# A change to a kernel

A Trainium2 kernel in Tile. Each change is traced through the code before it is run; then its result is given, and at the end why.

## The inputs

From the reference program:

~~~python
D_MODEL = 1024
BATCH = 1
SEQ = 512
DEPTH = 1
ATTN_HEADS = 8
HEAD_DIM = 64
ATTN_WIDTH = ATTN_HEADS * HEAD_DIM
CONV_WIDTH = D_MODEL - ATTN_WIDTH
CONV_KERNEL = 31
D_FF = 2816
FFN_KERNEL = 3
BLOCK_Q = 128
IN_WIDTH = 3 * ATTN_WIDTH + 2 * CONV_WIDTH
EPS = 1e-6
Q_BLOCK = 128
DA_HEADS = 4
DA_DIM = 64
NSA_HEADS = 8
NSA_GROUPS = 2
NSA_DIM = 64
NSA_CMP_BLOCK = 32
NSA_SEL_BLOCK = 64
NSA_TOPN = 16
NSA_WINDOW = 512
NSA_CMP_HIDDEN = 256
MEM_LEN = 256
CA_HEADS = 4
CA_DIM = 128
PEER_HEADS = 8
PEER_NKEYS = 128
PEER_EXPERTS = PEER_NKEYS * PEER_NKEYS
PEER_DKEY = 256
PEER_TOPK = 16
PEER_CHUNK = 128
DA_QK = DA_HEADS * 2 * DA_DIM
DA_V = DA_HEADS * 2 * DA_DIM
NSA_Q = NSA_HEADS * NSA_DIM
NSA_KV = 6 * NSA_GROUPS * NSA_DIM
NSA_G = NSA_HEADS * 3
IN_SIZES = (DA_QK, DA_QK, DA_V, NSA_Q, NSA_KV, NSA_G, D_MODEL, D_MODEL)
IN_TOTAL = DA_QK * 2 + DA_V + NSA_Q + NSA_KV + NSA_G + 2 * D_MODEL
_drawn_inputs = setup_inputs
def setup_inputs(seed=0):
    out = dict(first_inputs(seed))
    for name, value in second_inputs(seed + 1).items():
        if name != "x":
            out[name + "_2"] = value
    return out
def setup_inputs(seed=0):
    import zlib
    import numpy as np
    out = dict(_drawn_inputs(seed))
    spreads = {}
    factors = {'norm1_g': 4.583,
     'q_norm_g': 8.0,
     'k_norm_g': 8.0,
     'conv_dw_b': 5.653,
     'conv_ln_g': 5.972,
     'conv_ln_b': 8.0,
     'norm2_g': 4.765,
     'ffn_dw_b': 8.0,
     'norm_mix_2': 4.492,
     'diff_subln_2': 6.786,
     'nsa_cmp_pos_2': 3.713,
     'nsa_ck_w2_2': 2.725,
     'norm_cross_2': 8.0,
     'norm_mem_2': 8.0,
     'norm_ffn_2': 64.0,
     'norm_final_2': 8.061}
    for name, (base, spread) in spreads.items():
        noise = np.random.default_rng([zlib.crc32(name.encode()), seed]).standard_normal(out[name].shape)
        drawn = base * np.exp(spread * noise) if base else spread * noise
        out[name] = __import__('jax').numpy.asarray(drawn.astype(out[name].dtype))
    for name, factor in factors.items():
        out[name] = (out[name] * factor).astype(out[name].dtype)
    return out
~~~

## The kernel

This version passes the check below. Parts that the changes do not touch are left out, as marked.

~~~python
from contextlib import ExitStack
import concourse.bass as bass
import concourse.tile as tile
from concourse import mybir
from concourse.masks import make_identity
F32 = mybir.dt.float32
F32R = mybir.dt.float32r
BF16 = mybir.dt.bfloat16
I32 = mybir.dt.int32
U32 = mybir.dt.uint32
AF = mybir.ActivationFunctionType
ALU = mybir.AluOpType
AX = mybir.AxisListType
PSUM = bass.MemoryType.PSUM
DRAM = bass.MemoryType.DRAM
P = 128
S = 512
D = 1024
KB = D // P
NF = 22
EPS = 1e-6
NEG = -1.0e30
LAMBDA_INIT = 0.2
NT = 3
OFF = 3
FIRST = 8
TAPS0 = 4
TAPS = 6
ND = NT * P
NX = 64
NQ = P // NX
# ... lines 32 to 41 stand in the diff
class Stream:
    def __init__(self, nc, pool, chunks, raw_bufs, split_bufs):
        self.nc, self.pool, self.chunks = nc, pool, chunks
        self.raw_bufs, self.split_bufs = raw_bufs, split_bufs
        self.raw, self.parts = {}, {}
        self.nd = self.ns = self.ng = 0
        self.on_vector, self.all_vector = {"cw1": 2}, False
    def _load(self):
        i = self.nd
        key, ap, w = self.chunks[i]
        t = self.pool.tile([P, 1024], F32, name=f"wraw{i}", tag="wraw", bufs=self.raw_bufs)
        self.last_load = self.nc.sync.dma_start(t[:, :w], ap)
        self.raw[i] = t
        self.nd += 1
    def _split(self):
        i = self.ns
        while self.nd <= i:
            self._load()
        w = self.chunks[i][2]
        raw = self.raw.pop(i)
        hi = self.pool.tile([P, 1024], F32R, name=f"whi{i}", tag="whi", bufs=self.split_bufs)
        lo = self.pool.tile([P, 1024], F32R, name=f"wlo{i}", tag="wlo", bufs=self.split_bufs)
        self.nc.scalar.activation(hi[:, :w], raw[:, :w], AF.Copy)
        if self.all_vector or i % self.on_vector.get(self.chunks[i][0], 1) == 1:
            self.nc.vector.tensor_tensor(lo[:, :w], raw[:, :w], hi[:, :w].bitcast(F32), op=ALU.subtract)
        else:
            self.last_split = self.nc.gpsimd.tensor_tensor(lo[:, :w], raw[:, :w], hi[:, :w].bitcast(F32),
                                                           op=ALU.subtract)
        self.parts[i] = (hi, lo)
        self.ns += 1
    def ahead(self, loads, splits):
        while self.nd < min(len(self.chunks), self.ng + loads):
            self._load()
        while self.ns < min(len(self.chunks), self.ng + splits):
            self._split()
    def get(self, key):
        i = self.ng
        assert self.chunks[i][0] == key, (self.chunks[i][0], key)
        while self.ns <= i:
            self._split()
        r = self.parts.pop(i)
        self.ng += 1
        self.ahead(self.raw_bufs, self.split_bufs - 1)
        return r
class Kernel:
    def __init__(self, ctx, tc, a, out, stage=99, dbg=None):
        self.ctx, self.tc, self.nc, self.a, self.out = ctx, tc, tc.nc, a, out
        self.stage, self.dbg = stage, dbg or {}
        self.bgq = []
        self.cur_table, self.cur_users = None, []
    SETS = {AF.Exp: "natural_log_exp_and_others", AF.Ln: "natural_log_exp_and_others",
            AF.Silu: "silu_and_others", AF.Gelu: "gelu_and_others"}
    def act(self, out, in_, func, **kw):
        nc, tc = self.nc, self.tc
        name = self.SETS[func]
        if self.cur_table != name:
            with ExitStack() as after:
                for ins in self.cur_users:
                    after.enter_context(tc.issue_after(ins.ins))
                self.cur_load = nc.scalar.preload_act_table_set(name)
            self.cur_table, self.cur_users = name, []
        with tc.issue_after(self.cur_load.ins):
            self.cur_users.append(nc.scalar.activation(out, in_, func, **kw))
    def bg(self, n=1):
        while n > 0 and self.bgq:
            try:
                next(self.bgq[0])
                n -= 1
            except StopIteration:
                self.bgq.pop(0)
    def bg_all(self):
        while self.bgq:
            self.bg(1)
    def block(self, ps, hi, lo, x, kbs, start, stop):
        mm = self.nc.tensor.matmul
        sl = [slice(k * P, (k + 1) * P) for k in range(kbs)]
        for k in range(kbs):
            mm(ps, hi[:, sl[k]], x(k)[0], start=start and k == 0, stop=False)
            mm(ps, hi[:, sl[k]], x(k)[1], start=False, stop=False)
        for k in range(kbs):
# ... lines 122 to 127 left out
    def gemm(self, key, x, kbs=8, n=512, ps=None):
# ... lines 129 to 131 left out
        while done < kbs:
# ... lines 133 to 170 left out
    def run(self):
# ... lines 172 to 183 left out
        self.ws.ahead(1, 0)
        for db in range(KB):
            (nc.sync if db % 2 else nc.scalar).dma_start(self.xT[:, db, :], a["x"][db])
        self.ws.ahead(3, 1)
# ... lines 188 to 271 left out
    def mixer(self):
        tc, nc, a = self.tc, self.nc, self.a
        g1 = self.g["norm1_g"]
        with tc.tile_pool(name="mx", bufs=1) as mp, tc.tile_pool(name="mxp", bufs=1, space=PSUM) as pp:
# ... lines 276 to 349 left out
            def scaled_a(cb):
                glu[cb] = mp.tile([P, S], F32, name="ga", tag="tmp", bufs=5)
                nc.vector.tensor_tensor(glu[cb], pa.pop(cb), self.rstd, op=ALU.mult)
            def glu_b(cb):
# ... lines 354 to 362 left out
                nc.gpsimd.tensor_tensor(cpad[:, cb, 30:], glu.pop(cb), gb, op=ALU.mult)
# ... lines 364 to 418 left out
            def tail(b, sb):
                n = S - sb * P
                z = zs.pop((b, sb))
# ... lines 422 to 590 left out
    def mix2(self):
        tc, nc, a = self.tc, self.nc, self.a
        slopes = [2.0 ** -(h + 1) for h in range(8)]
        with tc.tile_pool(name="m2", bufs=1) as mp:
# ... lines 595 to 606 left out
            with tc.tile_pool(name="m2b", bufs=1) as bp, tc.tile_pool(name="m2bp", bufs=1, space=PSUM) as pp:
# ... lines 608 to 614 left out
                for nb in range(KB):
                    if nb + 1 < KB:
                        gate(nb + 1)
                    sg = [sgs.pop((nb, i)) for i in range(2)]
# ... lines 619 to 632 left out
    def attend2(self, mp, ap, pp, oa, slopes):
        tc, nc, a = self.tc, self.nc, self.a
        off = (0, 128, 384, 768)
        def scaled(key, name, tag, bufs, scale=None, dtype=F32):
# ... lines 637 to 703 left out
        def turn_a(h):
# ... lines 705 to 707 left out
            W0, W1 = Ws.pop((h, 0)), Ws.pop((h, 1))
# ... lines 709 to 715 left out
        def weigh_a(h):
            PT = PTs.pop(h)
# ... lines 718 to 729 left out
        def norm_a(h):
            o, sq = os_.pop(h)
# ... lines 732 to 803 left out
        def rows_b(i):
            Vb[i] = ap.tile([P, 4, P], F32, name=f"Vb{i}")
            to_rows(Vb[i], vts.pop(i))
# ... lines 807 to 848 left out
        def cmp_out(b):
            w = cm.pop(b)
# ... lines 851 to 863 left out
        def turn_b(b, s, i):
            W, r = Ws.pop((b, s, i)), sm.pop((b, s, i))
# ... lines 866 to 872 left out
        def weigh_b(b, i):
            PT = [PTs.pop((b, s, i)) for s in range(2)]
            av = avs[b]
            for kb in range(4):
# ... lines 877 to 881 left out
                if kb == 3 and i == 1:
                    nc.scalar.activation(obt[0][:, b, :], avs.pop(b), AF.Copy)
# ... lines 884 to 989 left out
    def cross(self):
        tc, nc, a = self.tc, self.nc, self.a
        c = 128 ** -0.5
        with tc.tile_pool(name="cx", bufs=1) as xp, tc.tile_pool(name="cxp", bufs=1, space=PSUM) as pp:
# ... lines 994 to 996 left out
                ps = self.gemm("cq", self.xg)
                if h == 0:
                    pr = pp.tile([P, S], F32, name="tr", tag="tr", bufs=2)
                    self.sums(pr, [self.ssq], self.ones)
                    self.rsq(self.rstd, pr, 1.0 / D, EPS, xp)
                q = xp.tile([P, S], F32, name="cq", tag="cq", bufs=2)
                nc.vector.tensor_tensor(q, ps, self.rstd, op=ALU.mult)
                W = xp.tile([P, 4, 256], F32, name="cW", tag="cW", bufs=2)
                m = xp.tile([P, 4], F32, name="cm", tag="cm", bufs=2)
                sm = xp.tile([P, 4], F32, name="csm", tag="csm", bufs=2)
                pss = []
                for j in range(2):
                    ps = pp.tile([P, 2, 256], F32, name="sc", tag="sc", bufs=3)
                    pss.append(ps)
                    for i in range(2):
                        qb = 2 * j + i
                        nc.tensor.matmul(ps[:, i, :], q[:, qb * P:(qb + 1) * P], self.mK[:, h, :],
                                         start=True, stop=True)
                    nc.vector.tensor_reduce(m[:, 2 * j:2 * j + 2], ps, axis=AX.X, op=ALU.max)
                nc.vector.tensor_scalar(m, m, -c, None, op0=ALU.mult)
                for qb in range(4):
                    self.act(W[:, qb, :], pss[qb // 2][:, qb % 2, :], AF.Exp, bias=m[:, qb:qb + 1],
                                         scale=c, accum_out=sm[:, qb:qb + 1])
                st[h] = W, sm
            def finish(h):
                W, r = st.pop(h)
                nc.vector.reciprocal(r, r)
                PT = xp.tile([P, 2, S], F32, name="cPT", tag="cPT", bufs=2)
                for qb in range(4):
                    nc.vector.tensor_scalar(W[:, qb, :], W[:, qb, :], r[:, qb:qb + 1], None, op0=ALU.mult)
                for j in range(2):
                    pt = pp.tile([P, 2, 2, P], F32, name="tr", tag="tr", bufs=2)
                    for i in range(2):
                        for mb in range(2):
                            nc.tensor.transpose(pt[:, mb, i, :], W[:, 2 * j + i, mb * P:(mb + 1) * P], self.ident)
                    nc.scalar.activation(PT[:, :, j * 256:(j + 1) * 256],
                                         pt.rearrange("p m i q -> p m (i q)"), AF.Copy)
                av = pp.tile([P, S], F32, name="av", tag="av", bufs=1)
                for mb in range(2):
                    nc.tensor.matmul(av, self.mV[:, mb, h * P:(h + 1) * P], PT[:, mb, :], start=(mb == 0), stop=(mb == 1))
                self.split(o[0][:, h, :], o[1][:, h, :], av)
            query(0)
            for h in range(1, 4):
                query(h)
                finish(h - 1)
            finish(3)
            for j in range(4):
                hi, lo = self.ws.get("co")
                for i in range(2):
                    nb = 2 * j + i
                    ps = self.pmm.tile([P, 512], F32, name="mm", tag="mm", bufs=2)
                    for kb in range(4):
                        sl = slice((i * 4 + kb) * P, (i * 4 + kb + 1) * P)
                        self.mm3(ps, (hi[:, sl], lo[:, sl]), (o[0][:, kb, :], o[1][:, kb, :]),
                                 start=(kb == 0), stop=(kb == 3))
                    nc.vector.tensor_tensor(self.xT[:, nb, :], ps, self.xT[:, nb, :], op=ALU.add)
                    self.norm_in(nb, self.xT[:, nb, :], self.g["norm_ffn_2"], self.xhi, self.xlo, self.ssq, xp)
    def peer(self):
        tc, nc, a = self.tc, self.nc, self.a
        dp = self.ctx.enter_context(tc.tile_pool(name="dram", bufs=1, space=DRAM))
        self.Gd = dp.tile([4 * NT, P, P, 32], F32, name="Gd")
        self.Ad = dp.tile([P, P, NU], F32, name="Ad")
        self.pieces = []
        self.last_gate = None
        self.nu, self.lag = P + NX, 6
        self.step, self.limit, self.total, self.credit = 0, 0, self.nu + P + 2 * self.lag, 0.0
        with tc.tile_pool(name="pe", bufs=1) as ep:
            self.gacc = ep.tile([P, D], F32, name="gacc")
            self.gw = ep.tile([P, P], F32, name="gw")
            self.gact = ep.tile([P, P], F32, name="gact")
            self.gidx = ep.tile([P, P], I32, name="gidx")
            self.xr = ep.tile([P, D], F32, name="xr")
            self.xact = ep.tile([P, NX], F32, name="xact")
            self.xidx = ep.tile([P, NX], I32, name="xidx")
            self.xx = ep.tile([P, D], F32, name="xx")
            self.us = [ep.tile([P, KB, NU], F32R, name=n) for n in ("ushi", "uslo")]
            self.gat = self.gathered(ep)
            with tc.tile_pool(name="pr", bufs=1) as rp, tc.tile_pool(name="prp", bufs=1, space=PSUM) as pp:
                e = self.route(ep, rp, pp)
            with tc.manual_schedule(engines={mybir.EngineType.PE}):
# ... lines 1077 to 1083 stand in the diff
        nc, a = self.nc, self.a
        lag = self.lag
        def fetch(tab, idx, k):
            t = ep.tile([P, D], F32, name="grow", tag="grow", bufs=7)
            with ExitStack() if self.ws.all_vector else self.tc.issue_after(self.ws.last_split.ins):
                nc.gpsimd.indirect_dma_start(out=t, out_offset=None, in_=tab.rearrange("a b d -> (a b) d"),
                                             in_offset=bass.IndirectOffsetOnAxis(ap=idx[:, k:k + 1], axis=0))
            return t
        def after():
            return self.tc.issue_after(self.last_gate.ins) if self.last_gate else ExitStack()
        def source(x):
            if self.xps is None:
                return
            for h in range(2):
                hs = slice(h * 512, (h + 1) * 512)
                nc.scalar.activation(self.xps[:, hs], x[:, hs], AF.Copy)
        jobs = [(self.xidx, k, self.xx, self.xact) for k in range(NX)]
        jobs += [(self.gidx, k, self.xr, self.gact) for k in range(P)]
        rows = {}
        for k in range(self.nu + lag):
            if k < self.nu:
                rows[k] = fetch(a["peer_ur_2"], *jobs[k][:2])
            if k >= lag:
                _, c, x, acc = jobs[k - lag]
                scr = ep.tile([P, D], BF16, name="gscr", tag="gscr", bufs=1)
                if k - lag in (0, NX):
                    source(x)
                x = x if self.xps is None else self.xps
                with after():
                    nc.vector.scalar_tensor_tensor(scr, rows.pop(k - lag), 1.0, x, op0=ALU.mult,
                                                   op1=ALU.mult, accum_out=acc[:, c:c + 1])
            if k == self.nu + lag - 1:
                self.act(self.gact, self.gact, AF.Gelu)
                nc.vector.tensor_tensor(self.gw, self.gw, self.gact, op=ALU.mult)
            yield
        for k in range(P + lag):
            if k < P:
                rows[k] = fetch(a["peer_v_2"], self.gidx, k)
            if k >= lag:
                with after():
                    nc.vector.scalar_tensor_tensor(self.gacc, rows.pop(k - lag), self.gw[:, k - lag:k - lag + 1],
                                                   self.gacc, op0=ALU.mult, op1=ALU.add)
            yield
    def fetch_step(self):
        next(self.gat)
        self.step += 1
    def fetch_steps(self, n):
        self.credit += n
        while self.credit >= 1.0 and self.step < min(self.limit, self.total):
            self.fetch_step()
            self.credit -= 1.0
        if self.step >= self.limit:
            self.credit = 0.0
    def route(self, ep, rp, pp):
        tc, nc, a = self.tc, self.nc, self.a
        sk = rp.tile([P, 16, P], F32, name="sk", tag="cand")
        self.xps = pp.tile([P, D], F32, name="xps")
        nc.sync.dma_start(sk, a["peer_sk"])
        iota_s = rp.tile([P, P], F32, name="iota", tag="tables")
        nc.gpsimd.iota(iota_s, pattern=[[1, P]], base=0, channel_multiplier=0, allow_small_or_imprecise_dtypes=True)
        tables = pp.tile([P, P + 16], F32, name="tables", tag="tables", bufs=1)
        iota, first = tables[:, :P], tables[:, P:]
        nc.vector.tensor_copy(iota, iota_s)
        xsum = rp.tile([P, NX], F32, name="xsum")
        nc.vector.tensor_reduce(xsum, self.ident.rearrange("p (q t) -> p t q", q=NQ), axis=AX.X, op=ALU.add)
        xblk = rp.tile([P, 2, 64], F32, name="xblk")
        nc.vector.memset(xblk, 0.0)
        tv = rp.tile([P, 4, 16, 16], F32, name="tv")
        tix = rp.tile([P, 4, 16, 16], U32, name="tix")
        mr = rp.tile([P, 256], F32, name="mr")
        def topk(v, ix, src, tmp):
            nc.vector.max(v[:, 0:8], src)
            nc.vector.max_index(ix[:, 0:8], v[:, 0:8], src)
            nc.vector.match_replace(tmp, v[:, 0:8], src, -3.0e38)
            nc.vector.max(v[:, 8:16], tmp)
            self.last_gate = nc.vector.max_index(ix[:, 8:16], v[:, 8:16], tmp)
        def query(b):
            ps = self.gemm("pq", self.xg)
            if b == 0:
                pr = pp.tile([P, S], F32, name="tr", tag="tr", bufs=1)
# ... lines 1164 to 1294 left out
        def gates(tb, p0=0, p1=4):
# ... lines 1296 to 1303 left out
            for x in range(first, end + 4, 4):
# ... lines 1305 to 1310 left out
                if k == 0:
                    self.write(len(self.pieces) - P // PIECE)
# ... lines 1313 to 1318 left out
                J, I = oh.pop(x)
# ... lines 1320 to 1322 left out
                def late(stg=stg, k=k, pg=pg, part=part):
                    nc.scalar.activation(stg[:, :, 4 * k:4 * k + 4], pg.rearrange("p c i -> p i c"), AF.Copy)
                    if k == 7:
                        for i0 in range(0, P, PIECE):
                            self.pieces.append((self.Gd[4 * (tb - 1) + part, :, i0:i0 + PIECE, :],
                                                stg[:, i0:i0 + PIECE]))
                yield GCOST
        def activate():
            while self.step < NX + self.lag:
# ... lines 1332 to 1342 left out
            for g in range(2):
                nc.tensor.matmul(pt[g * 64:(g + 1) * 64, 0, :NX], xblk[:, g], xsum, start=True, stop=True)
            ws = T[1][:, 2, :NX]
            nc.vector.tensor_tensor(ws, pt[:, 0, :NX], ws, op=ALU.mult)
            self.activated = True
            yield 1.0
        def both(main, side, every):
            for n, cost in enumerate(main, 1):
                yield cost
                if n % every == 0:
                    yield next(side, 0.0)
            yield from side
        def routing():
            self.pace = 2.2, 0.7
            yield from choose(1, 4, 4)
            self.limit = NX
            yield 7.0
            self.pace = 2.4, 1.25
            first = gates(1, NX // 32, 4)
            for _ in range(AHEAD):
                yield next(first)
            yield from both(first, early_choices(), 1)
            yield from both(late_gates(), last_choice(), 4)
            self.pace = 1.6, 2.0
            yield from gates(3)
        def early_choices():
            yield from choose(0)
            self.limit = self.total
            yield from choose(2)
        def last_choice():
            yield from activate()
            yield from choose(3)
        def late_gates():
            yield from gates(2)
            assert self.activated
            yield from gates(1, 0, NX // 32)
        e, work, credit = 0, routing(), 0.0
        self.pace = 2.2, 0.7
        with tc.manual_schedule(engines={mybir.EngineType.PE}):
            for b in range(8, 16):
                qt = query(b)
                if b >= 16 - EARLY:
                    self.stored_block(e, ep)
                    e += 1
                scores(b, qt[:, 0])
                if b == 8:
                    early = choose(1, 0, 4)
                for _ in range((1, 1, 1, 3, 1, 0, 0, 0)[b - 8]):
                    next(early)
                if b == 12:
                    self.limit = NX // 2
                self.fetch_steps(1.0)
            for _ in early:
                pass
            while work:
                self.stored_block(e, ep)
                credit += self.pace[0]
                while work and credit > 0.0:
                    cost = next(work, None)
                    if cost is None:
                        work = None
                    else:
                        credit -= cost
                e += 1
                self.fetch_steps(self.pace[1])
        return e
    def write(self, n):
        for _ in range(min(n, len(self.pieces))):
            with self.tc.issue_after(self.ws.last_load.ins):
                self.nc.sync.dma_start(*self.pieces.pop(0))
    def stored_block(self, e, ep):
        t = self.expert_block(e, ep)
        self.nc.scalar.dma_start(self.Ad[e], t)
        self.write(1)
    def combine(self, ep, e):
        tc, nc, a = self.tc, self.nc, self.a
        with tc.tile_pool(name="pv", bufs=1) as vp, tc.tile_pool(name="pvp", bufs=1, space=PSUM) as pp:
            self.ws.all_vector = True
            self.xps = None
            vh = self.cp.tile([P, 4, D], F32R, name="vh", tag="xhi")
# ... lines 1423 to 1434 stand in the diff
            def load(i):
                if i >= P:
                    return
                e = order[i]
                if i not in raw:
                    load_v(i)
                if i % GB == 0:
                    g = vp.tile([P, 4 * NT, GB, 32], F32, name="rgat", tag="rgat", bufs=2) if i else rgat
                    for b in ((slice(4 * NT - 1, 4 * NT),) if i == 0 else (slice(0, 4 * NT),)):
                        nc.sync.dma_start(g[:, b], self.Gd[b, :, e:e + GB, :].rearrange("b j i t -> j b i t"))
                    for c in range(GB):
                        gat[i + c] = g[:, :, c]
                if e < e0:
                    act[i] = vp.tile([P, NU], F32, name="ract", tag="ract", bufs=4)
                    nc.sync.dma_start(act[i], self.Ad[e])
            units = [P + P - e]
            def unit():
                units[0] -= 1
                left = self.total - self.step - self.credit
                self.fetch_steps(left / (units[0] - 6) if units[0] > 6 else left + 1.0)
            def fresh(i):
                if i < P and order[i] >= e0:
                    act[i] = self.expert_block(order[i], ep)
                    unit()
            def prep(i):
                if i >= P:
                    return
                r = raw.pop(i)
                nc.scalar.activation(vh[:, i % 4, :], r, AF.Copy)
                nc.vector.tensor_tensor(vl[:, i % 4, :], r, vh[:, i % 4, :].bitcast(F32), op=ALU.subtract)
                g = vp.tile([P, 512], F32, name="gg", tag="gg", bufs=2)[:, :ND]
                gt, x = gat.pop(i), NX // 32
                gb = g.rearrange("p (b t) -> p b t", t=32)
                nc.scalar.activation(gb[:, :x], gt[:, :x], AF.Copy)
                self.last_gate = nc.vector.tensor_tensor(gb[:, x:], gt[:, x:],
                                                         act.pop(i).rearrange("p (b t) -> p b t", t=32), op=ALU.mult)
                hi = vp.tile([P, ND], F32R, name="gahi", tag="gahi", bufs=4)
                lo = vp.tile([P, ND], F32R, name="galo", tag="galo", bufs=4)
                self.split(hi, lo, g)
                ga[i] = hi, lo
            mm = nc.tensor.matmul
            def add(i, tb, halves=(0, 1)):
                ts = slice(tb * P, (tb + 1) * P)
                hi, lo = ga[i]
                for h in halves:
                    ds = slice(h * 512, (h + 1) * 512)
                    for x, v in ((hi, vh), (hi, vl), (lo, vh)):
                        mm(acc[tb][h], x[:, ts], v[:, i % 4, ds], start=False,
                           stop=(i == P - 1 and x is lo), skip_group_check=True)
            rgat, i0 = vp.tile([P, 4 * NT, GB, 32], F32, name="rgat", tag="rgat", bufs=2), order[0]
            nc.sync.dma_start(rgat[:, :-1], self.Gd[:4 * NT - 1, :, i0:i0 + GB, :].rearrange("b j i t -> j b i t"))
            if e < e0:
                self.stored_block(e, ep)
                e += 1
            for tb in range(NT):
                for db in range(KB):
                    h, c = divmod(db, 4)
                    mm(acc[tb][h][:, c * P:(c + 1) * P], self.xT[:, db, (tb + 1) * P:(tb + 2) * P], self.ident,
                       start=(c == 0), stop=True, skip_group_check=True)
            vraw = self.cp.tile([P, 4, D], F32, name="vraw", tag="xT")
            for i in range(4):
# ... lines 1496 to 1510 stand in the diff
            for i in range(P):
                load(i + 5)
                fresh(i + FLEAD)
                prep(i + LEAD)
                if i < P - LAST:
                    for tb in range(NT):
                        add(i, tb)
                unit()
            for tb in range(NT):
                for h in range(2):
                    for i in range(P - LAST, P):
                        add(i, tb, (h,))
            ng = ep.tile([P, D], F32, name="ng", tag="grow", bufs=7)
            nc.gpsimd.dma_start(ng, a["norm_final_2"].to_broadcast([P, D]))
            ss = vp.tile([P, 4, 2], F32, name="fss")
            rs = vp.tile([P, 4], F32, name="frs")
            rt = vp.tile([P, 2, 4], F32, name="frt")
            for tb, src in enumerate([[self.gacc[:, :512], self.gacc[:, 512:]]] + acc):
                for h in range(2):
                    sq = vp.tile([P, 512], F32, name="fsq", tag="gg", bufs=2)
                    nc.scalar.activation(sq, src[h], AF.Square, accum_out=ss[:, tb, h:h + 1])
                c = slice(tb, tb + 1)
                s, r, y, t = ss[:, tb, 0:1], rs[:, c], rt[:, 0, c], rt[:, 1, c]
                nc.vector.tensor_tensor(s, s, ss[:, tb, 1:2], op=ALU.add)
                self.act(y, s, AF.Ln, bias=self.eps_t, scale=1.0 / D)
                self.act(y, y, AF.Exp, scale=-0.5)
                nc.vector.scalar_tensor_tensor(t, s, EPS * D, y, op0=ALU.add, op1=ALU.mult)
                nc.vector.scalar_tensor_tensor(t, t, -0.5 / D, y, op0=ALU.mult, op1=ALU.mult)
                nc.vector.scalar_tensor_tensor(r, t, 1.5, y, op0=ALU.add, op1=ALU.mult)
                o = ep.tile([P, D], F32, name="o", tag="grow", bufs=7)
                for h in range(2):
                    ds = slice(h * 512, (h + 1) * 512)
                    nc.vector.scalar_tensor_tensor(o[:, ds], src[h], r, ng[:, ds], op0=ALU.mult, op1=ALU.mult)
                    (nc.sync if h else nc.scalar).dma_start(self.out[tb * P:(tb + 1) * P, ds], o[:, ds])
def blocks(w, nb=None):
    K, N = w.shape
    kb = K // 128
    return w.reshape(kb, 128, N // 128, 128).transpose(2, 1, 0, 3).reshape(N // 128, 128, kb * 128)
def cols(v):
    return v.reshape(-1, 128).T
def layout(i):
    import numpy as np
    o = {}
    o["x"] = i["x"][0].T.reshape(8, 128, 512)
    w = blocks(i["w_in"][0])
    q, k, v, ga, gb = ([n + b for b in range(4)] for n in (0, 4, 8, 12, 16))
    order = [ga[0], gb[0], q[0], k[0], ga[1], gb[1], v[0], q[1], k[1], ga[2], gb[2], q[2], k[2], v[1],
             ga[3], q[3], k[3], gb[3], v[2], v[3]]
    o["w_in"] = w[order]
    w = i["w_out"][0]
    o["w_out"] = np.concatenate([blocks(w[:512]), blocks(w[512:])]).reshape(8, 2, 128, 512).transpose(0, 2, 1, 3)
    o["w_out"] = o["w_out"].reshape(8, 128, 1024)
    w = blocks(i["w_up"][0])
    o["w_up"] = w[[j * 22 + b for b in range(22) for j in range(2)]]
    o["w_down"] = blocks(i["w_down"][0])
    for n in ("norm1_g", "norm2_g", "norm_mix_2", "norm_cross_2", "norm_mem_2", "norm_ffn_2"):
        o[n] = cols(i[n][0])
    o["conv_dw_w"] = i["conv_dw_w"][0].reshape(31, 4, 128).transpose(2, 1, 0)
    o["conv_dw_b"] = cols(i["conv_dw_b"][0])
    o["conv_ln_g"] = cols(i["conv_ln_g"][0])
    o["conv_ln_b"] = cols(i["conv_ln_b"][0])
    o["q_norm_g"] = i["q_norm_g"][0].reshape(64, 1)
    o["k_norm_g"] = i["k_norm_g"][0].reshape(64, 1)
    o["ffn_dw_w"] = i["ffn_dw_w"][0].reshape(3, 22, 128).transpose(2, 1, 0)
    o["ffn_dw_b"] = cols(i["ffn_dw_b"][0])
    w2 = i["w_in_2"][0]
    qa, ka, va, qb, kvb, gb, ga, gg = np.split(w2, np.cumsum([512, 512, 512, 512, 768, 24, 1024]), axis=1)
    o["w_va"] = blocks(va)
    o["w_qka"] = np.stack([blocks(qa), blocks(ka)], 1).reshape(8, 128, 1024)
    o["w_kvb"] = blocks(kvb)
    o["w_gb"] = gb.reshape(8, 128, 24).transpose(1, 0, 2).reshape(128, 192)
    o["w_qb"] = blocks(qb.reshape(1024, 2, 4, 64).transpose(0, 2, 1, 3).reshape(1024, 512))
    o["w_gate"] = np.stack([blocks(ga), blocks(gg)], 1).reshape(16, 128, 1024)
    wb = i["w_branch_b_2"][0].reshape(2, 4, 64, 1024).transpose(1, 0, 2, 3).reshape(512, 1024)
    o["w_branch"] = np.concatenate([blocks(i["w_branch_a_2"][0]), blocks(wb)], axis=2)
    o["w_out_2"] = blocks(i["w_out_2"][0])
    o["w_cross_q_2"] = blocks(i["w_cross_q_2"][0])
    kv = i["w_cross_kv_2"][0]
    o["w_ck"] = blocks(kv[:, :512])
    o["w_cv"] = kv[:, 512:].reshape(4, 2, 128, 512).transpose(0, 2, 1, 3).reshape(4, 128, 1024)
# ... lines 1591 to 1621 left out
~~~

## The check

Each version is built for the chip and then run in the instruction-level simulator with its race detector on. The run must end, and the outputs must be finite and agree with the reference within bounds. A version can fail by a data race, a semaphore race, a deadlock, NaN or inf, wrong values, a read of memory that it has not written, or a refusal by the build. The simulator fills memory that was never written with NaN and refuses most reads of bytes that still belong to an earlier tile. Tile gives a tile its slot at its first write; tiles of one tag take their slots in the order in which the code first writes them, while other ready work may be reordered; a deadlock over slots is found when the kernel is built. The race detector takes semaphore waits and drains, with what follows from them, as order. Queue order serves between TensorE's matmuls and transposes, except in the row-tile case below; on another engine it does not order a compute instruction's write after an earlier compute instruction's read, whatever the distance. It also counts as data races, when nothing orders them, two engines on one PSUM bank and 32-partition quadrant, reads included; two matmuls from different row tiles of one tiling mode into one bank and quadrant; and two Pool instructions in which different Q7 cores both read or both write the same 16 partitions, the cores being counted from each operand's start partition. A wait on an engine's compute instruction covers its earlier compute instructions. Most reads of SBUF or PSUM bytes last written under another tensor's name are refused, padding included.

## Change 1, to the kernel above

~~~diff
--- before.py
+++ after.py
@@ -32,10 +32,9 @@
 NU = ND - NX
 EARLY = 8
 GB = 8
-SBLK = 8
 PIECE = 64
 LEAD = 2
-FLEAD = 4
+FLEAD = 7
 LAST = 3
 GCOST = 0.85
 AHEAD = 3
@@ -1077,7 +1076,7 @@
                 self.combine(ep, e)
     def expert_block(self, e, pool):
         ps = self.gemm("u", lambda kb: (self.us[0][:, kb, :], self.us[1][:, kb, :]), n=NU)
-        t = pool.tile([P, NU], F32, name="act", tag="act", bufs=4)
+        t = pool.tile([P, NU], F32, name="act", tag="act", bufs=FLEAD)
         self.act(t, ps[:, :NU], AF.Gelu)
         return t
     def gathered(self, ep):
@@ -1423,12 +1422,8 @@
             vl = self.cp.tile([P, 4, D], F32R, name="vl", tag="xlo")
             acc = [[pp.tile([P, 512], F32, name=f"acc{tb}{h}") for h in range(2)] for tb in range(NT)]
             raw, act, gat, ga = {}, {}, {}, {}
-            e0 = min(P, e + max(len(self.pieces), SBLK))
-            old, new = list(range(0, e0 // GB * GB, GB)), list(range(e0 // GB * GB, P, GB))
-            order, no, nn = [], len(old), len(new)
-            while old or new:
-                o = (new if new and (not old or (2 * len(new) - 1) * no >= 2 * len(old) * nn) else old).pop(0)
-                order += range(o, o + GB)
+            e0 = -(-(e + len(self.pieces)) // GB) * GB
+            order = list(range(e0, P)) + list(range(e0))
             def load_v(i):
                 raw[i] = vraw[:, i % 4, :]
                 nc.sync.dma_start(raw[i], a["peer_v_2"][order[i]])
@@ -1496,15 +1491,15 @@
                 load_v(i)
             for i in range(4):
                 load(i)
-            for i in range(FLEAD):
-                fresh(i)
-            ahead = list(range(LEAD))
             while e < e0:
-                if ahead and e0 - e <= len(ahead):
-                    prep(ahead.pop(0))
                 self.stored_block(e, ep)
                 e += 1
                 unit()
+            ahead = list(range(LEAD))
+            for i in range(FLEAD):
+                if FLEAD - i <= len(ahead):
+                    prep(ahead.pop(0))
+                fresh(i)
             for i in ahead:
                 prep(i)
             load(4)
~~~

### Trace

1. The hunks, in order.
 - Constants: `SBLK` goes and `FLEAD` becomes 7.
 - `expert_block`: tag `act` has 7 slots instead of 4. A slot is 320 fp32, 1280 bytes, since `NU = 384 - 64`.
 - `combine`: `e0` becomes `e + len(self.pieces)` rounded up to 8. `order` becomes e0..127 followed by 0..e0-1, so `order[0]` is `e0`, not 0.
 - Start-up: the stored blocks now run first, then the `fresh` calls with `prep(0)` and `prep(1)` among them. The tags touched include `act`, `gg`, `gahi` and `galo`; the DRAM tiles are `Gd` and `Ad`.

2. Is `SBLK` still used? Its one printed use is in the removed `e0` line. `FLEAD` is a module constant, read when `expert_block` is called. The names close.

3. Do 7 slots of `act` suffice? At start-up each stored tile is consumed by its DMA to `Ad`, then fresh(0..6) take seven tiles. prep(0) comes when `FLEAD - i <= len(ahead)`, 7-5=2, so at i=5 before fresh(5). prep(1) comes at i=6. In the main loop trip 0 calls fresh(7), whose slot is that of act[0], already read by prep(0). Trip i calls fresh(i+7) with acts i+2..i+6 live and prep(i) long issued. No allocation waits for a later read. The growth is 3 x 1280 = 3840 bytes per partition, and the total cannot be formed because pools are left out.

4. Does the weight stream keep its order? `get("u")` walks chunks in sequence. Stored blocks take e up to e0-1, then fresh(0) takes order[0]=e0, fresh(1) e0+1, and on to 127. That is ascending, and later entries have e < e0 and read `Ad`. It closes. If e0 were 128, `order` would be 0..127 and all would be stored, which is also consistent.

5. Does `ract` with 4 slots hold? load(i+5) runs before prep(i+2), so entries i+2..i+5 are live: four. The slot reused belonged to i+1, read in the preceding trip. `vraw` index (i+5)%4 equals (i+1)%4, also already read. The `Ad[e]` reads come after P-e0 positions of fresh ones, with all writes earlier in the code. These close.

6. Are groups of `rgat` aligned? e0 is a multiple of 8 and P-e0 is too, so each `i % GB == 0` begins eight consecutive experts. Group i=16 reuses the slot of group 0, loaded at trip 11; prep(7) was in trip 5. This closes.

7. Is `Gd` written where the first group reads it? The writer of `Gd` is `write`, which pops pieces in FIFO order. A part yields two pieces at k=7: `for i0 in range(0, P, PIECE)` with PIECE=64, hence experts 0..63 first and 64..127 second. The first early read is `rgat[:, :-1]` from parts 0..10, the second is load(0), which reads part 11 for `e:e+GB`.

8. How many pieces wait when `combine` starts? In `gates`, `late` is defined just before `yield GCOST` and is not called between them. The loop runs to `end + 4`, one trip beyond the last group, which fits a call of `late` in the following trip; the call itself is in left-out lines. On that reading the last part's two pieces are appended in the closing trip, after the final yield, and `next(work, None)` then returns None with no `stored_block` in between. The earlier part's pieces are gone: at k=0 all but two are written, and the eight steps of 0.85 at pace 1.6 span about four blocks, each writing one. So two pieces are the likely backlog: part 11, experts 0..63, then part 11, experts 64..127. Parts 0..10 are complete, so the `rgat[:, :-1]` read closes.

9. What is written before load(0)? After the `rgat[:, :-1]` load comes one `stored_block` under `if e < e0`, whose `self.write(1)` pops the piece for experts 0..63. Then come the accumulator matmuls, `vraw`, four `load_v`, and load(0..3). Only after these does `while e < e0` run the next `stored_block` and pop the piece for experts 64..127. In the old order the merge test at start is (2nn-1)*no >= 2*no*nn, false, so an old group was first and order[0]=0; the single written piece covered experts 0..7. That single early block fits a backlog of two.

10. Is e0 now at 64 or above? The loop starts at e=8. The gates give 96 steps of 0.85. Of these 64 steps, 54.4 units, run at pace 2.4, about 23 blocks; 32 steps, 27.2 units, run at 1.6, about 17; the `yield 7.0` takes about 3. That is at least about 51 before any cost of `choose`. The half of `choose(1)` and the three full ones need add at most four blocks to reach e=55, where e+2=57 rounds to 64. `early` is stepped at least seven times for half a choose, so about 14 yields per full choose are plausible. The costs are not printed, but e near 65 to 75 follows from costs near 1. So e0 is very probably 64 or more.

11. With e0=72, load(0) reads `Gd[11, :, 72:80, :]` while the piece `Gd[11, :, 64:128, :]` is still in `self.pieces`. Tile takes dependencies from traced order, so the later write is held after the read, not the reverse. `Gd` is a fresh DRAM tile and no other printed line writes those bytes. The read meets memory never written, whatever the schedule.

12. Could the backlog be one? If a `stored_block` fell between `late` and the end, the early block would write the 64..127 piece and load(0) would be valid. That depends on left-out lines; the printed placement of `late` speaks against it.

13. Weighing: stream order, slots and groups close. The SBUF growth is small but unsummed. The main fault is the load(0) read of part 11 ahead of its second piece, met at the first group and fixed by traced order. The forecast is a read of unwritten DRAM, with doubt resting on the backlog count.

Verdict before the run: it reads memory that it has not written, or goes out of bounds (chance of passing: 27 in 100).

### Result

The version produced NaN or inf.

~~~text
NonfiniteError: Gd_8835 has 32768 nan elements, 100%
~~~

## Trying a fix

Step 11 found it. The message's `Gd` with 32768 nan elements, 100%, is the read in `load(0)` of one part: 128 x `GB` 8 x 32. The repair must write the waiting pieces before that read; emptying `self.pieces` there keeps the new `order`.

~~~diff
--- before.py
+++ after.py
@@ -1490,4 +1490,5 @@
             for i in range(4):
                 load_v(i)
+            self.write(len(self.pieces))
             for i in range(4):
                 load(i)
~~~

`self.write(len(self.pieces))` traces every remaining store before `load(0)`, so Tile makes the read wait for it, whatever the backlog. Later `write(1)` calls find an empty list. `e0` is computed earlier and stays the same; no tile or slot is added. The store's edge to `last_load` points backwards and closes no cycle. The remaining risk is a second fault in the longer `fresh` lead or the reordered experts, which the first one may have hidden. Chance of passing: 85 in 100.

The patched version passed the check.

The run confirms that storing the waiting pieces before `load(0)` is enough; the patched version was not run on a chip. The patch cures the fault and keeps `order`, `FLEAD` and the new start-up sequence. It gives up spreading the remaining `Gd` stores over the later stored blocks. By the traced order the call could also stand directly after the `if e < e0` block; that place was not run. The exact `e0` and backlog remain unprinted.

## Why change 1 failed

Tile takes dependencies from the traced order, so a write traced after a read is held after it and cannot feed it. Before the change `order[0]` was 0, and the one piece already stored covered experts 0..7; the later stored blocks wrote the rest before `load(8)`. On a chip (not run) the load would return whatever `Gd` held before, so gate weights would be wrong.

The trace in hindsight. The verdict named the right fault; it was reported as NaN because the simulator fills memory never written with NaN. Step 11 decided it, resting on steps 7 to 10. The recounts hold: 64 x 0.85 / 2.4 is about 23 blocks, 32 x 0.85 / 1.6 is 17, and `e` = 55 with two pieces rounds to 64.

Two points rested on left-out lines: the call of `late` in step 8 and the cost of `choose` in step 10, where "e near 65 to 75" was an estimate. The failing run answers the doubt of step 12: a fully unwritten group of the last part supports a pending second piece and an `e0` of at least 64. The passing run found no fault in the slots, stream order or space of steps 3 to 6.

To carry over. When a change reorders which slice is consumed first, check that no deferred write still queued at that point covers any part of the new first slice, since the old order may have been served by the one piece already issued.
